# An accumulating load on the GpSimd queue, with its own semaphore, in the Pool start-up code

A Trainium2 kernel in raw Bass, reviewed for correctness before it was run.

## The reference

~~~python
import jax, jax.numpy as jnp
from jax import lax
import numpy as np
D_MODEL = 2048
BATCH = 1
SEQ = 512
DEPTH = 1
CHUNK = 64
W_A = D_MODEL // 2
W_B = D_MODEL // 2
D_MIX = W_A + W_B
H_A = 8
D_K = W_A // H_A
D_V = W_A // H_A
CONV_WIDTH = 31
N_IN = 4 * W_A + 3 * W_B
EPS = 1e-6
LB_FLOOR = 1e-30
kernel_name = "hgrn2_conformer_hybrid_trunk"
def rmsnorm(x, g):
    xf = x.astype(jnp.float32)
    y = xf * lax.rsqrt(jnp.mean(xf * xf, axis=-1, keepdims=True) + EPS)
    return (y * g.astype(jnp.float32)).astype(x.dtype)
def layernorm(x, g, b):
    xf = x.astype(jnp.float32)
    mu = jnp.mean(xf, axis=-1, keepdims=True)
    var = jnp.mean(jnp.square(xf - mu), axis=-1, keepdims=True)
    y = (xf - mu) * lax.rsqrt(var + EPS)
    return (y * g.astype(jnp.float32) + b.astype(jnp.float32)).astype(x.dtype)
def layer_lower_bounds(lb_logits):
    p = jax.nn.softmax(lb_logits.astype(jnp.float32), axis=0)
    return jnp.cumsum(p, axis=0) - p[0:1]
def hgrn2_mixer(q, fz, iv, lb, norm_g):
    B, T, _ = q.shape
    nc = T // CHUNK
    def heads(u, d):
        return u.astype(jnp.float32).reshape(B, nc, CHUNK, H_A, d).transpose(1, 0, 3, 2, 4)
    lb_h = lb.astype(jnp.float32).reshape(H_A, 1, D_K)
    zq = heads(q, D_K) * (D_K ** -0.5)
    zf = heads(fz, D_K)
    v = heads(iv, D_V)
    log_lb = jnp.log(jnp.maximum(lb_h, LB_FLOOR))
    log_f = jnp.logaddexp(log_lb, jnp.log1p(-lb_h) + jax.nn.log_sigmoid(zf))
    k = (1.0 - lb_h) * jax.nn.sigmoid(-zf)
    causal = jnp.tril(jnp.ones((CHUNK, CHUNK), dtype=bool))[:, :, None]
    def step(S, inp):
        qc, kc, vc, gc = inp
        b = jnp.cumsum(gc, axis=-2)
        diff = b[..., :, None, :] - b[..., None, :, :]
        decay = jnp.where(causal, jnp.exp(jnp.where(causal, diff, 0.0)), 0.0)
        scores = jnp.einsum('bhtk,bhtsk,bhsk->bhts', qc, decay, kc)
        o = jnp.einsum('bhts,bhsv->bhtv', scores, vc) \
            + jnp.einsum('bhtk,bhkv->bhtv', qc * jnp.exp(b), S)
        b_last = b[..., -1:, :]
        S_new = jnp.exp(b_last[..., 0, :])[..., None] * S \
            + jnp.einsum('bhsk,bhsv->bhkv', kc * jnp.exp(b_last - b), vc)
        return S_new, o
    S0 = jnp.zeros((B, H_A, D_K, D_V), jnp.float32)
    _, o = lax.scan(step, S0, (zq, k, v, log_f))
    o = o.transpose(1, 0, 3, 2, 4).reshape(B, T, H_A, D_V)
    o = o * lax.rsqrt(jnp.mean(o * o, axis=-1, keepdims=True) + EPS) * norm_g.astype(jnp.float32)
    return o.reshape(B, T, W_A).astype(q.dtype)
def conformer_conv(u, ug, dw_k, dw_b, ln_g, ln_b):
    a = u * jax.nn.sigmoid(ug)
    y = lax.conv_general_dilated(
        a, dw_k.astype(a.dtype)[:, None, :],
        window_strides=(1,), padding=[(CONV_WIDTH - 1, 0)],
        dimension_numbers=('NWC', 'WIO', 'NWC'), feature_group_count=W_B)
    y = y + dw_b.astype(y.dtype)
    y = layernorm(y, ln_g, ln_b)
    return jax.nn.silu(y)
def setup_inputs(seed: int = 0) -> dict:
    key = jax.random.key(seed)
    ks = jax.random.split(key, 12)
    f32 = jnp.float32
    x = jax.random.normal(ks[0], (BATCH, SEQ, D_MODEL), f32)
    pre_norm_g = 1.0 + 0.05 * jax.random.normal(ks[1], (DEPTH, D_MODEL), f32)
    post_norm_g = 1.0 + 0.05 * jax.random.normal(ks[2], (DEPTH, D_MODEL), f32)
    w_in = jax.random.normal(ks[3], (DEPTH, D_MODEL, N_IN), f32) * D_MODEL ** -0.5
    lb_logits = 0.5 * jax.random.normal(ks[4], (DEPTH, W_A), f32)
    hg_norm_g = 1.0 + 0.05 * jax.random.normal(ks[5], (DEPTH, D_V), f32)
    dw_kernel = jax.random.normal(ks[6], (DEPTH, CONV_WIDTH, W_B), f32) * CONV_WIDTH ** -0.5
    dw_bias = 0.02 * jax.random.normal(ks[7], (DEPTH, W_B), f32)
    conv_ln_g = 1.0 + 0.05 * jax.random.normal(ks[8], (DEPTH, W_B), f32)
    conv_ln_b = 0.02 * jax.random.normal(ks[9], (DEPTH, W_B), f32)
    w_out = jax.random.normal(ks[10], (DEPTH, D_MIX, D_MODEL), f32) * D_MIX ** -0.5
    return {"x": x, "pre_norm_g": pre_norm_g, "post_norm_g": post_norm_g, "w_in": w_in,
            "lb_logits": lb_logits, "hg_norm_g": hg_norm_g, "dw_kernel": dw_kernel,
            "dw_bias": dw_bias, "conv_ln_g": conv_ln_g, "conv_ln_b": conv_ln_b, "w_out": w_out}
def reference(x, pre_norm_g, post_norm_g, w_in, lb_logits, hg_norm_g, dw_kernel,
              dw_bias, conv_ln_g, conv_ln_b, w_out):
    lower_bounds = layer_lower_bounds(lb_logits)
    split_pts = [W_A, 2 * W_A, 3 * W_A, 4 * W_A, 4 * W_A + W_B, 4 * W_A + 2 * W_B]
    for l in range(DEPTH):
        h = rmsnorm(x, pre_norm_g[l])
        proj = jnp.einsum('btd,dn->btn', h, w_in[l].astype(h.dtype))
        q, fz, iv, gate_a, u, ug, gate_b = jnp.split(proj, split_pts, axis=-1)
        o_a = hgrn2_mixer(q, fz, iv, lower_bounds[l], hg_norm_g[l]) * jax.nn.silu(gate_a)
        o_b = conformer_conv(u, ug, dw_kernel[l], dw_bias[l], conv_ln_g[l], conv_ln_b[l]) \
            * jax.nn.silu(gate_b)
        mixed = jnp.concatenate([o_a, o_b], axis=-1)
        y = jnp.einsum('btm,md->btd', mixed, w_out[l].astype(mixed.dtype))
        x = x + rmsnorm(y, post_norm_g[l])
    return x
_drawn_inputs = setup_inputs
def setup_inputs(seed=0):
    import zlib
    import numpy as np
    out = dict(_drawn_inputs(seed))
    spreads = {}
    factors = {'dw_bias': 3.836, 'conv_ln_g': 2.777, 'conv_ln_b': 7.651}
    for name, (base, spread) in spreads.items():
        noise = np.random.default_rng([zlib.crc32(name.encode()), seed]).standard_normal(out[name].shape)
        drawn = base * np.exp(spread * noise) if base else spread * noise
        out[name] = __import__('jax').numpy.asarray(drawn.astype(out[name].dtype))
    for name, factor in factors.items():
        out[name] = (out[name] * factor).astype(out[name].dtype)
    return out
~~~

## The kernel before

This version passed the check below.

Parts that the change does not touch are left out, as marked.

~~~python
from contextlib import ExitStack
import concourse.bass as bass
from concourse import mybir
def build_layer(nc, x, pre_norm_g, post_norm_g, w_in, lb_logits, hg_norm_g, dw_kernel, dw_bias,
                conv_ln_g, conv_ln_b, w_out, out):
    fp32, fp32r, i8 = mybir.dt.float32, mybir.dt.float32r, mybir.dt.int8
    ALU, ACT, AX = mybir.AluOpType, mybir.ActivationFunctionType, mybir.AxisListType
    ds = bass.ds
    P = 128
    _, T, D = x.shape
    W_A = lb_logits.shape[1]
    W_B = dw_bias.shape[1]
    TAPS = dw_kernel.shape[1]
    H = W_A // P
    J = W_B // P
    KT = D // P
    HK = KT // 2
    TT = T // P
    UW = HK * P
    RING = 4
    EPS, LB_FLOOR = 1e-6, 1e-30
    Q_SCALE = float(P) ** -0.5
    LN2_50 = 34.657359027997264
    WARM = 20
    FIRST = (0, 2, 1, 3)
    AHEAD = 2
    CONV_T, HEAD_T = 3, 4
    CONV_U, HEAD_U = 2 * CONV_T, 2 * HEAD_T
    N_HEAD = J * CONV_U
    N_OUT = N_HEAD + H * HEAD_U
    CHUNKS = D // 512
    OUT_U = (W_A + W_B) // (2 * P)
    N_END = N_OUT + CHUNKS * OUT_U
    COL_Q, COL_F, COL_V, COL_GA = 0, W_A, 2 * W_A, 3 * W_A
    COL_U, COL_UG, COL_GB = 4 * W_A, 4 * W_A + W_B, 4 * W_A + 2 * W_B
    CONV_COLS = (COL_UG, COL_U)
    HEAD_COLS = (COL_F, COL_Q, COL_GB, COL_GA)
    VH = 4
    VW = VH * P
    VK = UW // VW
    GROUPS_V = J // VH
    LEVELS = {0: 64, 1: 32, 4: 4}
    MID_K, MID_Q = 2, 3
    WHOLE = 2
    RUN, GROUP = 8, 32
    GROUPS = P // GROUP
    MID_W = [GROUP - RUN * (i + 1) for i in range(3)]
    MID_AT = [GROUPS * sum(MID_W[:i]) for i in range(4)]
    MID = MID_AT[3]
    NEAR = 3 * P // 2
    NEAR_COPIES = 4
    MID_COPIES = 6
    COPIES = NEAR_COPIES + WHOLE + MID_COPIES + 1
    FOUR_MASK, TWO_MASK, NEAR_MASK = MID, MID + P // 2, MID + P
    HALF = T // 2
    PAIRS = [0, 1, 2] + [H // 2 + q for q in range(J // 2)] + [3]
    MIX_AT = [2 * q + r for q in PAIRS for r in range(2)]
    ctx = ExitStack()
    with ctx:
        def sb(name, shape, dt=fp32):
            return ctx.enter_context(nc.sbuf_tensor(name, shape, dt))
        def sems(names):
            return [ctx.enter_context(nc.semaphore(n)) for n in names.split()]
        h_hi = sb("h_hi", [P, KT * T], fp32r)
        h_lo = sb("h_lo", [P, KT * T], fp32r)
        w_raw = sb("w_raw", [P, RING * UW])
        w_hi = sb("w_hi", [P, RING * UW], fp32r)
        w_lo = sb("w_lo", [P, RING * UW], fp32r)
        mix = sb("mix", [P, KT * T])
        gates = sb("gates", [P, J * T])
        work = sb("work", [P, 20 * T + HALF])
        def part(n, k=1):
            return work[:, n * T:(n + k) * T]
        t1, t2, t3, t4 = (part(n) for n in range(4))
        bcum, key, qry, kmod = (part(n) for n in range(4, 8))
        lev = [part(8), part(9), part(10), work[:, 11 * T:12 * T + HALF], work[:, 12 * T + HALF:13 * T + HALF]]
        kdec, qdec, vals, probs, sgate, lnr, state = (
            work[:, n * T + HALF:(n + 1) * T + HALF] for n in range(13, 20))
        SQ_U = 6
        sq_slot = (SQ_U + 3) % RING
        sq_hi = w_hi[:, sq_slot * UW:sq_slot * UW + T]
        sq_lo = w_hi[:, sq_slot * UW + T:sq_slot * UW + 2 * T]
        PADW = TAPS - 1 + T
        apad = [work[:, 10 * T + r * PADW:10 * T + (r + 1) * PADW] for r in range(2)]
        glu = kdec
        grow = work[0:KT, 0:P]
        gcol = work[:, T:T + KT]
        stage = work[:, 4 * T:4 * T + 3 * P]
        ident = sb("ident", [P, P])
        ones = sb("ones", [P, P])
        ones_r = sb("ones_r", [P, P], fp32r)
        near = sb("near", [P, 3 * HALF])[:, :]
        near_even, near_odd, near_two = (near[:, n * HALF:(n + 1) * HALF] for n in range(3))
        mask = sb("mask", [P, NEAR_MASK + P], i8)
        NPAR = TAPS + 4
        par = sb("par", [P, NPAR * J + 1])
        par3 = par[:, 0:NPAR * J].rearrange("p (n j) -> p n j", j=J)
        HGC = NPAR * J
        tap = sb("tap", [P, 2 * (TAPS + 1)])
        lnp = sb("lnp", [P, 2])
        lbw = sb("lbw", [P, 4 * H])
        lbp = sb("lbp", [P, 3 * H])
        hcur = sb("hcur", [P, 3])
        ebl = sb("ebl", [P, TT])
        ssq = sb("ssq", [P, TT * CHUNKS])
        rst = sb("rst", [P, 2 * TT])
        epsb = sb("epsb", [P, 1])
        EPSB = epsb[:, 0:1]
        near_mask = mask[:, NEAR_MASK:]
        banks = ctx.enter_context(nc.psum_tensor("banks", [P, 8 * 512], fp32))
        def bank(n, k=1):
            return banks[:, n * 512:(n + k) * 512]
        def x_pair(th, k):
            return bank(2 + (k // 2) % 6)[:, (k % 2) * 2 * P:(k % 2 + 1) * 2 * P]
        def h_pair(h, th, k):
            return h[:, k * T + th * 2 * P:k * T + (th + 1) * 2 * P]
        LV0, LV1, XB, OB = bank(4), bank(5), bank(6), bank(7)
        (gain_in, par_in, res_in, stored) = sems("gain_in par_in res_in stored")
        x_in = sems("x_in0a x_in0b x_in1a x_in1b x_in2 x_in3")
        raw_in = sems("raw_in0 raw_in1 raw_in2 raw_in3")
        (hi_done, lo_done, unit_done) = sems("hi_done lo_done unit_done")
        (pool_c, ident_ready, masks_ready, par_t, par_ready, lb_v, lb_s) = sems(
            "pool_c ident_ready masks_ready par_t par_ready lb_v lb_s")
        (gain_t, gain_col, eps_ready, x_ss, x_rst, x_scaled, x_tr, x_hi, x_lo, x_sq, x_ln) = sems(
            "gain_t gain_col eps_ready x_ss x_rst x_scaled x_tr x_hi x_lo x_sq x_ln")
        (ug_s, ug_taken, glu_ready, u_taken, gb_taken, tap_ready, tap_done, ysum_done) = sems(
            "ug_s ug_taken glu_ready u_taken gb_taken tap_ready tap_done ysum_done")
        (mean_done, cen_done, csq_done, vacc_done, var_done, lnr_s) = sems(
            "mean_done cen_done csq_done vacc_done var_done lnr_s")
        (ln_x, ln_v, ln_s, ln_sig) = sems("ln_x ln_v ln_s ln_sig")
        (gate_taken, gate_s, gate_ls, gate_sig, gate_ready) = sems(
            "gate_taken gate_s gate_ls gate_sig gate_ready")
        (hc_ready, f_s, f_v, f_la, key_ready, q_taken, v_taken) = sems(
            "hc_ready f_s f_v f_la key_ready q_taken v_taken")
        (lev_d, lev_e, lev_ready, kdec_e, kdec_ready, qdec_e, qdec_ready, ebl_ready) = sems(
            "lev_d lev_e lev_ready kdec_e kdec_ready qdec_e qdec_ready ebl_ready")
        (lev_done, vals_ready, kt_done, kt_taken, probs_done) = sems(
            "lev_done vals_ready kt_done kt_taken probs_done")
        (st_done, st_v, o_done, osq_done, osq_hi, norm_done, rs_s, on_done, head_done) = sems(
            "st_done st_v o_done osq_done osq_hi norm_done rs_s on_done head_done")
        (mhi_done, mlo_done, y_mm, y_taken, y_sq, y_ssum, y_rs, y_out) = sems(
            "mhi_done mlo_done y_mm y_taken y_sq y_ssum y_rs y_out")
        block = ctx.enter_context(nc.Block())
        def cut(t, m, odd):
            return t.rearrange("p (g two m) -> p g two m", two=2, m=m)[:, :, odd, :]
        def mid(t, i, blocks=TT):
            t = t.rearrange("p (c x) -> p c x", c=blocks)[:, :, MID_AT[i]:MID_AT[i + 1]]
            return t.rearrange("p c (g w) -> p c g w", g=GROUPS)
        def after(t, i, blocks=TT):
            return t.rearrange("p (c g x) -> p c g x", c=blocks, g=GROUPS)[:, :, :, RUN * (i + 1):]
        def runs(t, m):
            return t.rearrange("p (g m) -> p g m", m=m)
        def every_block(m, blocks=TT):
            return m.rearrange("p (one t) -> p one t", one=1).broadcast_to([P, blocks, m.shape[1]])
        def out_parts(tt):
            w = 512 if tt == TT - 1 else D
            return [(a, a + w) for a in range(0, D, w)]
        def run_pairs(m):
            return [(2 * m * r, m * r) for r in range(P // (2 * m))]
        def x_tr_count(th, k):
            return k // 4 + 1 if th == 0 else KT // 4 + k // 4 + 1
        def held(eng, value):
            return value if isinstance(value, int) else eng.to_reg(value)
        @block.sync
        def _(sp):
            def load_unit(n, slot, src, width):
                sp.dma_start(w_raw[:, slot * UW:(slot + 1) * UW].rearrange("p (k c) -> p k c", c=width),
                             src.rearrange("(k p) c -> p k c", p=P)).then_inc(raw_in[slot], 16)
            def in_unit(n, slot, half, col):
                load_unit(n, slot, w_in[0, half * UW:(half + 1) * UW, ds(col, P)], P)
            def first_loads():
                for at, n in enumerate(FIRST):
                    in_unit(n, n, n % 2, CONV_COLS[n // 2])
                    if at >= 2:
                        x_load(at)
                par_loads()
            def conv_loads(j):
                for s in range(CONV_U):
                    n = CONV_U * j + s
                    if n < RING:
                        continue
                    sp.wait_ge(raw_in[n % RING], 16 * (n // RING))
                    sp.wait_ge(lo_done, FIRST.index(n - RING) + 1 if n < 2 * RING else n - RING + 1)
                    if s < 4:
                        in_unit(n, n % RING, s % 2, CONV_COLS[s // 2] + j * P)
                    else:
                        k = VK * (2 * (j % VH) + s - 4)
                        load_unit(n, n % RING, w_in[0, k * P:(k + VK) * P, ds(COL_V + j // VH * VW, VW)], VW)
            def x_load(tt):
                if tt < 2:
                    for half in range(2):
                        a, b = half * UW, (half + 1) * UW
                        sp.dma_start(mix[:, tt * D + a:tt * D + b], x[0, tt * P:(tt + 1) * P, a:b]).then_inc(x_in[2 * tt + half], 16)
                else:
                    sp.dma_start(mix[:, tt * D:(tt + 1) * D], x[0, tt * P:(tt + 1) * P, :]).then_inc(x_in[2 + tt], 16)
            def par_loads():
                dwr = dw_kernel[0].rearrange("w (j c) -> (w j) c", c=P)
                R1 = TAPS * J - P
                sp.dma_start(stage[:, 0:P], dwr[0:P, :]).then_inc(par_in, 16)
                sp.dma_start(stage[0:R1, P:2 * P], dwr[P:TAPS * J, :]).then_inc(par_in, 16)
                sp.dma_start(stage[R1:R1 + J, P:2 * P], dw_bias[0].rearrange("(j c) -> j c", c=P)).then_inc(par_in, 16)
                for n, v in enumerate((conv_ln_g, conv_ln_b, lb_logits)):
                    sp.dma_start(stage[n * J:(n + 1) * J, 2 * P:3 * P], v[0].rearrange("(j c) -> j c", c=P)).then_inc(par_in, 16)
                sp.dma_start(stage[3 * J:3 * J + 1, 2 * P:3 * P], hg_norm_g).then_inc(par_in, 16)
            x_load(0)
            x_load(1)
            first_loads()
            for j in range(J):
                conv_loads(j)
            with sp.Fori(0, H) as h:
                for u in range(HEAD_U):
                    n = N_HEAD + HEAD_U * h + u
                    cut_before = held(sp, n - RING + 1)
                    sp.wait_ge(raw_in[u % RING], 16)
                    sp.wait_ge(lo_done, cut_before)
                    in_unit(n, u % RING, u % 2, HEAD_COLS[u // 2] + h * P)
            with sp.Fori(0, CHUNKS) as c:
                for s in range(OUT_U):
                    n = N_OUT + OUT_U * c + s
                    cut_before = held(sp, n - RING + 1)
                    sp.wait_ge(raw_in[s % RING], 16)
                    sp.wait_ge(lo_done, cut_before)
                    load_unit(n, s % RING, w_out[0, 2 * P * PAIRS[s]:2 * P * (PAIRS[s] + 1), ds(c * 512, 512)], 512)
            parts = 0
            for tt in range(TT):
                for a, b in out_parts(tt):
                    parts += 1
                    sp.wait_ge(y_out, parts)
                    sp.dma_start(out[0, tt * P:(tt + 1) * P, a:b], mix[:, tt * D + a:tt * D + b]).then_inc(stored, 16)
            sp.wait_ge(stored, 16 * parts)
        @block.gpsimd
        def _(pool):
            g = nc.gpsimd
            count = [0]
            def link(ins):
                count[0] += 1
                ins.then_inc(pool_c, 1)
                pool.wait_ge(pool_c, count[0])
            link(g.memset(ones[:], 1.0))
            link(g.memset(ident[:], 1.0))
            g.affine_select(out=ident[:], in_=ident[:], pattern=[[-1, P]], compare_op=ALU.is_equal,
                            fill=0.0, base=0, channel_multiplier=1).then_inc(ident_ready, 1)
            link(g.memset(mask[:], 1))
            def lo_unit(n, s):
                if not (isinstance(n, int) and n < RING):
                    pool.wait_ge(hi_done, n + 1)
                a = slice(s * UW, (s + 1) * UW)
                g.tensor_tensor(w_lo[:, a], w_raw[:, a], w_hi[:, a].bitcast(fp32), ALU.subtract).then_inc(lo_done, 1)
            def mask_step(n, second):
                if n < 3:
                    w = mask[:, MID_AT[n]:MID_AT[n + 1]].rearrange("p (g w) -> p g w", g=GROUPS)
                    first, then = [[-GROUP, GROUPS], [0, MID_W[n]]], [[GROUP, GROUPS], [0, MID_W[n]]]
                    low, base = -RUN * n, RUN * (n + 1) - 1
                elif n < 5:
                    m, at = ((4, FOUR_MASK), (2, TWO_MASK))[n - 3]
                    w = mask[:, at:at + P // 2].rearrange("p (g m) -> p g m", m=m)
                    first, then = [[-2 * m, P // (2 * m)], [0, m]], [[2 * m, P // (2 * m)], [0, m]]
                    low, base = 0, m - 1
                else:
                    w = near_mask.rearrange("p (g m) -> p g m", m=2)
                    first, then = [[-2, P // 2], [0, 2]], [[2, P // 2], [1, 2]]
                    low, base = 0, 0
                if not second:
                    return g.affine_select(out=w, in_=w, pattern=first, compare_op=ALU.is_ge, fill=0.0, base=low,
                                           channel_multiplier=1)
                return g.affine_select(out=w, in_=w, pattern=then, compare_op=ALU.is_ge, fill=0.0, base=base,
                                       channel_multiplier=-1)
            PEEL = 3
            for at, n in enumerate(FIRST):
                pool.wait_ge(hi_done, at + 1)
                lo_unit(n, n)
            for n in range(RING, PEEL * RING):
                lo_unit(n, n % RING)
                if 4 <= n < 10:
                    link(mask_step(n - 4, False))
                    link(mask_step(n - 4, True))
            g.memset(probs, 0.0).then_inc(masks_ready, 1)
            with pool.Fori(PEEL, N_END // RING) as i:
                for s in range(RING):
                    lo_unit(RING * i + s, s)
        @block.scalar
        def _(act):
            A = nc.scalar.activation
            def hi_unit(n, slot, q, first=False, squares=None):
                act.wait_ge(raw_in[slot], 16 * (q + 1))
                if squares is not None:
                    act.wait_ge(norm_done, squares)
                if not first:
                    act.wait_ge(unit_done, n - RING + 1)
                a = slice(slot * UW, (slot + 1) * UW)
                A(w_hi[:, a], w_raw[:, a], ACT.Copy).then_inc(hi_done, 1)
            def softplus_of_abs(src, tmp, sem, base):
                A(tmp, src, ACT.Abs).then_inc(sem, 1)
                act.wait_ge(sem, base + 1)
                A(tmp, tmp, ACT.Exp, scale=-1.0).then_inc(sem, 1)
                act.wait_ge(sem, base + 2)
                A(tmp, tmp, ACT.Ln, bias=1.0).then_inc(sem, 1)
            nc.scalar.preload_act_table_set("natural_log_exp_and_others")
            act.dma_start(grow, pre_norm_g[0].rearrange("(k c) -> k c", c=P)).then_inc(gain_in, 16)
            def x_root(tt, sums):
                act.wait_ge(x_ss, sums)
                A(rst[:, tt:tt + 1], ssq[:, tt:tt + 1], ACT.Ln, scale=1.0 / D, bias=EPSB).then_inc(x_ln, 1)
                act.wait_ge(x_ln, tt + 1)
                A(rst[:, tt:tt + 1], rst[:, tt:tt + 1], ACT.Exp, scale=-0.5).then_inc(x_rst, 1)
            def x_stats_halves(tt):
                for half in range(2):
                    act.wait_ge(x_in[2 * tt + half], 16)
                    A(gates[:, half * UW:(half + 1) * UW], mix[:, tt * D + half * UW:tt * D + (half + 1) * UW], ACT.Square,
                      accum_out=ssq[:, 4 + 2 * tt + half:5 + 2 * tt + half]).then_inc(x_sq, 1)
                act.wait_ge(x_sq, 2 * tt + 2)
                A(ssq[:, tt:tt + 1], ssq[:, 4 + 2 * tt:5 + 2 * tt], ACT.Identity,
                  bias=ssq[:, 5 + 2 * tt:6 + 2 * tt]).then_inc(x_ss, 1)
                x_root(tt, tt + 1)
            def x_hi_part(th, k):
                act.wait_ge(x_tr, x_tr_count(th, k))
                A(h_pair(h_hi, th, k), x_pair(th, k), ACT.Copy, scale=gcol[:, k:k + 1]).then_inc(x_hi, 1)
            act.wait_ge(eps_ready, 1)
            x_stats_halves(0)
            x_stats_halves(1)
            hi_unit(0, 0, 0, first=True)
            act.wait_ge(gain_col, 1)
            for k in range(4):
                x_hi_part(0, k)
            hi_unit(2, 2, 0, first=True)
            for k in range(4, 12):
                x_hi_part(0, k)
            hi_unit(1, 1, 0, first=True)
            for k in range(12, KT):
                x_hi_part(0, k)
            hi_unit(3, 3, 0, first=True)
            act.wait_ge(x_in[5], 16)
            A(gates[:, D:2 * D], mix[:, 3 * D:4 * D], ACT.Square, accum_out=ssq[:, 3:4]).then_inc(x_ss, 1)
            x_root(2, 4)
            x_root(3, 4)
            for k in range(KT):
                x_hi_part(1, k)
            act.wait_ge(lb_v, 1)
            A(lbw[:, 0:H], lbw[:, 0:H], ACT.Exp).then_inc(lb_s, 1)
            act.wait_ge(lb_v, 5)
            A(lbp[:, 0:H], lbw[:, H:2 * H], ACT.Ln, scale=-1.0, bias=1.0).then_inc(lb_s, 1)
            A(lbw[:, 3 * H:4 * H], lbw[:, 2 * H:3 * H], ACT.Ln).then_inc(lb_s, 1)
            def take_v(i):
                act.wait_ge(unit_done, CONV_U * VH * (i + 1))
                for a in range(VH):
                    A(mix[:, (VH * i + a) * T:(VH * i + a + 1) * T].rearrange("p (c k) -> p c k", k=P),
                      bank(4, TT).rearrange("p (c n) -> p c n", n=512)[:, :, a * P:(a + 1) * P], ACT.Copy).then_inc(v_taken, 1)
            def conv_channel(j):
                for s in range(CONV_U):
                    n = CONV_U * j + s + AHEAD
                    if n >= RING:
                        hi_unit(n, n % RING, n // RING)
                    if s == 0 and j and j % VH == 0:
                        take_v(j // VH - 1)
                    if s == 2:
                        act.wait_ge(unit_done, CONV_U * j + 2)
                        if j:
                            act.wait_ge(u_taken, j)
                        softplus_of_abs(bank(0), glu, ug_s, 3 * j)
                    if s == 3:
                        act.wait_ge(ug_taken, j + 1)
                        A(glu, glu, ACT.Exp).then_inc(glu_ready, 1)
            for j in range(J):
                conv_channel(j)
            def ln_square(j):
                act.wait_ge(cen_done, J)
                if j >= 2:
                    act.wait_ge(vacc_done, j - 1)
                A((t1, t2)[j % 2], mix[:, (H + j) * T:(H + j + 1) * T], ACT.Square).then_inc(csq_done, 1)
            def ln_rstd():
                act.wait_ge(var_done, 1)
                A(lnr, bank(3), ACT.Ln, scale=1.0 / W_B, bias=EPSB).then_inc(lnr_s, 1)
                act.wait_ge(lnr_s, 1)
                A(lnr, lnr, ACT.Exp, scale=-0.5).then_inc(lnr_s, 1)
            def ln_tile(j, s):
                if s == 0:
                    act.wait_ge(gb_taken, j + 1)
                    act.wait_ge(ln_v, 7 * j + 2)
                    A(t3, t1, ACT.Abs).then_inc(ln_s, 1)
                    A(t4, gates[:, ds(j * T, T)], ACT.Abs).then_inc(ln_s, 1)
                    act.wait_ge(ln_s, 4 * j + 2)
                    A(part(2, 2), part(2, 2), ACT.Exp, scale=-1.0).then_inc(ln_s, 1)
                    act.wait_ge(ln_s, 4 * j + 3)
                    A(part(2, 2), part(2, 2), ACT.Ln, bias=1.0).then_inc(ln_s, 1)
                if s == 1:
                    act.wait_ge(ln_v, 7 * j + 5)
                    A(t3, t3, ACT.Exp).then_inc(ln_sig, 1)
            def own(h, u, first):
                base = N_HEAD + HEAD_U * h
                if u == 2:
                    act.wait_ge(unit_done, base + 2)
                    if not first:
                        act.wait_ge(head_done, h - 1) if not isinstance(h, int) or h > 1 else None
                    softplus_of_abs(bank(0), t1, f_s, 3 * h)
                if u == 3:
                    act.wait_ge(f_v, 8 * h + 2)
                    if not first:
                        act.wait_ge(kdec_ready, h)
                        act.wait_ge(qdec_ready, h)
                    A(key, t3, ACT.Exp, scale=-1.0, bias=hcur[:, 0:1]).then_inc(key_ready, 1)
                    A(t1, t2, ACT.Abs, bias=hcur[:, 2:3]).then_inc(f_la, 1)
                    act.wait_ge(f_la, 3 * h + 1)
                    A(t1, t1, ACT.Exp, scale=-1.0).then_inc(f_la, 1)
                    act.wait_ge(f_la, 3 * h + 2)
                    A(t1, t1, ACT.Ln, bias=1.0).then_inc(f_la, 1)
                if u == 4:
                    act.wait_ge(unit_done, base + 4)
                    if not first:
                        act.wait_ge(lev_done, 4 * h - 3)
                    A(near_odd, cut(bank(1), 1, 1)[:, :, 0], ACT.Copy, scale=Q_SCALE)
                    A(qry, bank(1), ACT.Copy, scale=Q_SCALE).then_inc(q_taken, 1)
                    for n in range(4):
                        act.wait_ge(lev_d, 7 * h + n + 1)
                        A(lev[n], lev[n], ACT.Exp).then_inc(lev_e, 1)
                if u == 5:
                    act.wait_ge(lev_d, 7 * h + 5)
                    A(lev[4], lev[4], ACT.Exp).then_inc(lev_e, 1)
                    act.wait_ge(lev_d, 7 * h + 6)
                    even_two = near.rearrange("p (x w) -> p x w", x=3)[:, 0::2, :]
                    A(even_two, even_two, ACT.Exp).then_inc(lev_e, 1)
                    act.wait_ge(lev_d, 7 * h + 7)
# ... lines 421 to 541 left out
        def _(dve):
            V = nc.vector
# ... lines 544 to 551 left out
            def x_lo_part(th, k):
                dve.wait_ge(x_hi, KT * th + 2 * (k // 2) + 2)
                V.scalar_tensor_tensor(h_pair(h_lo, th, k), x_pair(th, k), gcol[:, k:k + 1], h_pair(h_hi, th, k).bitcast(fp32),
                                       ALU.mult, ALU.subtract).then_inc(x_lo, 1)
            dve.wait_ge(ident_ready, 1)
            V.tensor_copy(ones_r[:, :], ones[:, :])
            dve.wait_ge(gain_t, 1)
# ... lines 559 to 565 left out
            V.tensor_tensor_reduce(gates[:, 0:D], mix[:, 2 * D:3 * D], mix[:, 2 * D:3 * D], scale=1.0, scalar=0.0,
                                   op0=ALU.mult, op1=ALU.add, accum_out=ssq[:, 2:3]).then_inc(x_ss, 1)
            x_scale(2)
            x_scale(3)
            for k in range(KT):
                x_lo_part(1, k)
            dve.wait_ge(par_t, 1)
            V.tensor_copy(par[:, :], bank(2)[:, 0:NPAR * J + 1]).then_inc(par_ready, 1)
            dve.wait_ge(par_ready, 1)
            lgt = par3[:, TAPS + 3, :]
            V.tensor_tensor(lbw[:, 0:H], lgt, lgt, ALU.subtract).then_inc(lb_v, 1)
            dve.wait_ge(lb_s, 1)
            V.reciprocal(lbw[:, H:2 * H], lbw[:, 0:H]).then_inc(lb_v, 1)
            dve.wait_ge(lb_v, 2)
            V.tensor_tensor(lbw[:, 0:H], lbw[:, 0:H], lbw[:, H:2 * H], ALU.mult).then_inc(lb_v, 1)
            dve.wait_ge(lb_v, 3)
            V.tensor_tensor(lbw[:, H:2 * H], lbw[:, 0:H], lbw[:, 0:H], ALU.subtract).then_inc(lb_v, 1)
            dve.wait_ge(lb_v, 4)
            V.tensor_scalar(lbw[:, 2 * H:3 * H], lbw[:, H:2 * H], LB_FLOOR, 2.0 ** 50, ALU.max, ALU.mult).then_inc(lb_v, 1)
            dve.wait_ge(lb_s, 3)
            V.tensor_scalar(lbp[:, H:2 * H], lbw[:, 3 * H:4 * H], LN2_50, None, ALU.subtract).then_inc(lb_v, 1)
            dve.wait_ge(lb_v, 6)
            V.tensor_tensor(lbp[:, 2 * H:3 * H], lbp[:, 0:H], lbp[:, H:2 * H], ALU.subtract).then_inc(lb_v, 1)
            def conv_taps(j, r, a, b):
                acc = bank(2 + r)
                tp = tap[:, r * (TAPS + 1):(r + 1) * (TAPS + 1)]
                for w in range(a, b):
                    src = apad[r][:, w:w + T]
                    if w == 0:
                        V.tensor_scalar(acc, src, tp[:, 0:1], tp[:, TAPS:TAPS + 1], ALU.mult, ALU.add).then_inc(tap_done, 1)
                    else:
                        dve.wait_ge(tap_done, TAPS * j + w)
                        dst = acc if w < TAPS - 1 else mix[:, ds((H + j) * T, T)]
                        V.scalar_tensor_tensor(dst, src, tp[:, w:w + 1], acc, ALU.mult, ALU.add).then_inc(tap_done, 1)
            def add_to_sum(j, first):
                dve.wait_ge(tap_done, TAPS * (j + 1))
# ... lines 602 to 604 left out
                else:
                    dve.wait_ge(ysum_done, j)
                    V.tensor_tensor(lnr, lnr, y, ALU.add).then_inc(ysum_done, 1)
            def finish_conv(j, r, s, first):
                a, b = ((11, 17), (17, 23), (23, 27), (27, TAPS))[s]
# ... lines 610 to 634 left out
            def centre():
                dve.wait_ge(mean_done, 1)
                for j in range(J):
                    y = mix[:, (H + j) * T:(H + j + 1) * T]
                    V.scalar_tensor_tensor(y, bank(2), -1.0 / W_B, y, ALU.mult, ALU.add).then_inc(cen_done, 1)
            def add_squares(j0, j1):
                for j in range(j0, j1):
                    dve.wait_ge(csq_done, j + 1)
                    sq = (t1, t2)[j % 2]
                    if j:
                        dve.wait_ge(vacc_done, j)
                        V.tensor_tensor(t3, t3, sq, ALU.add).then_inc(vacc_done, 1)
                    else:
                        V.tensor_copy(t3, sq).then_inc(vacc_done, 1)
            def ln_tile(j, s, first):
                y = mix[:, ds((H + j) * T, T)]
                gb = gates[:, ds(j * T, T)]
                if s == 0:
# ... lines 653 to 657 left out
                    dve.wait_ge(ln_x, j + 1)
                    V.tensor_scalar(t1, t1, lnp[:, 0:1], lnp[:, 1:2], ALU.mult, ALU.add).then_inc(ln_v, 1)
                if s == 1:
                    dve.wait_ge(ln_s, 4 * (j + 1))
                    V.scalar_tensor_tensor(t3, t1, 0.0, t3, ALU.min, ALU.subtract).then_inc(ln_v, 1)
                    V.scalar_tensor_tensor(t4, gb, 0.0, t4, ALU.min, ALU.subtract).then_inc(ln_v, 1)
                    dve.wait_ge(ln_v, 7 * j + 4)
                    V.tensor_tensor(t3, t3, t4, ALU.add).then_inc(ln_v, 1)
                    V.tensor_tensor(t2, t1, gb, ALU.mult).then_inc(ln_v, 1)
                if s == 2:
# ... lines 668 to 670 left out
            def own(h, u, first):
                base = N_HEAD + HEAD_U * h
                if u == 2:
# ... lines 674 to 677 left out
                    V.scalar_tensor_tensor(t2, bank(0), 0.0, t1, ALU.min, ALU.subtract).then_inc(f_v, 1)
                    V.scalar_tensor_tensor(t3, bank(0), 0.0, t1, ALU.max, ALU.add).then_inc(f_v, 1)
                if u == 3:
                    dve.wait_ge(f_la, 3 * h + 1)
                    dve.wait_ge(hc_ready, h + 1)
                    V.tensor_scalar(t2, t2, hcur[:, 0:1], hcur[:, 1:2], ALU.add, ALU.max).then_inc(f_v, 1)
                    dve.wait_ge(f_la, 3 * h + 3)
                    dve.wait_ge(f_v, 8 * h + 3)
                    V.tensor_tensor(t2, t2, t1, ALU.add).then_inc(f_v, 1)
                    dve.wait_ge(f_v, 8 * h + 4)
                    if not first:
                        dve.wait_ge(qdec_e, h)
                    for c in range(TT):
                        v = slice(c * P, (c + 1) * P)
                        V.tensor_tensor_scan(bcum[:, v], ones[:, :], t2[:, v], 0.0, ALU.mult, ALU.add).then_inc(f_v, 1)
                    dve.wait_ge(f_v, 8 * h + 8)
                    level_diffs(0, 4)
# ... lines 695 to 746 left out
            def take_scores(g, k, src):
                if k:
                    copied = held(dve, COPIES * g + k)
                    dve.wait_ge(masks_ready, 1)
                    dve.wait_ge(probs_done, copied)
                if k < NEAR_COPIES:
# ... lines 753 to 785 left out
            def late(g, u, first, last=False):
# ... lines 787 to 792 left out
                if 1 <= u <= 4:
                    scored = held(dve, 4 * g + u)
                    used = held(dve, g)
                    dve.wait_ge(masks_ready, 1)
                    dve.wait_ge(lev_done, scored)
                    if u == 1 and not first:
# ... lines 799 to 802 left out
                if u == 4:
# ... lines 804 to 808 left out
                    for c in range(1, TT - 1):
                        dve.wait_ge(st_v, (TT - 1) * g + c)
                        V.scalar_tensor_tensor(state[:, c * P:(c + 1) * P], state[:, (c - 1) * P:c * P], ebl[:, c:c + 1],
                                               XB[:, c * P:(c + 1) * P], ALU.mult, ALU.add).then_inc(st_v, 1)
                if u == SQ_U and not last:
                    dve.wait_ge(osq_hi, g + 1)
# ... lines 815 to 821 left out
            for u in range(HEAD_U):
# ... lines 823 to 827 left out
                if u >= 6:
                    add_squares(J // 2 * (u - 6), J // 2 * (u - 5))
            dve.wait_ge(masks_ready, 1)
            def head_rest(h, first):
                for u in range(HEAD_U):
# ... lines 833 to 869 left out
            for tt in range(TT):
                dve.wait_ge(y_sq, TT * (CHUNKS - 1) + tt + 1)
                V.tensor_reduce(rst[:, TT + tt:TT + tt + 1], ssq[:, tt * CHUNKS:(tt + 1) * CHUNKS], AX.X, ALU.add).then_inc(y_ssum, 1)
                take_y(CHUNKS - 1, tt)
                dve.wait_ge(y_rs, 2 * (tt + 1))
                dve.wait_ge(y_taken, TT * (CHUNKS - 1) + tt + 1)
                for a, b in out_parts(tt):
                    y = mix[:, tt * D + a:tt * D + b]
                    V.scalar_tensor_tensor(y, y, rst[:, tt:tt + 1], work[:, 4 * T + tt * D + a:4 * T + tt * D + b],
                                           ALU.mult, ALU.add).then_inc(y_out, 1)
        @block.tensor
        def _(pe):
            mm = nc.tensor.matmul
            pe.wait_ge(ident_ready, 1)
            def keep_warm(n):
                for _ in range(n):
# ... lines 886 to 934 left out
            for n in range(RING):
# ... lines 936 to 942 left out
                if n == 1:
# ... lines 944 to 947 left out
                    nc.tensor.transpose(bank(2)[:, 2 * P:2 * P + last], stage[0:last, 2 * P:3 * P],
                                        ident[0:last, 0:last]).then_inc(par_t, 1)
            def project(n, slot, half, b):
                pe.wait_ge(lo_done, n + 1)
# ... lines 952 to 989 left out
            def slot(g, u, first, last=False):
                if u == 0:
# ... lines 992 to 994 left out
                    for c in range(TT):
                        lv = (LV0, LV1)[c // 2][:, (c % 2) * NEAR:(c % 2 + 1) * NEAR]
                        ins = mm(lv.rearrange("p (x w) -> p x w", x=3), kmod[:, c * P:(c + 1) * P],
                                 near.rearrange("p (x c w) -> p x c w", x=3, c=TT)[:, :, c, :], start=True, stop=True)
                    ins.then_inc(lev_done, 1)
                if 1 <= u <= 3:
# ... lines 1001 to 1110 left out
_INS = ["x", "pre_norm_g", "post_norm_g", "w_in", "lb_logits", "hg_norm_g", "dw_kernel", "dw_bias",
        "conv_ln_g", "conv_ln_b", "w_out"]
def kernel(**inputs):
# ... lines 1114 to 1118 left out
    for name in _INS:
        a = np.ascontiguousarray(inputs[name])
        arrays[f"in_{name}"] = a
        args.append(nc.dram_tensor(f"in_{name}", a.shape, mybir.dt.from_np(a.dtype), kind="ExternalInput").ap())
    shape = inputs["x"].shape
    args.append(nc.dram_tensor("out_y", shape, mybir.dt.float32, kind="ExternalOutput").ap())
# ... lines 1125 to 1128 left out
~~~

## The change

During Pool's set-up, before it starts producing low-order weight halves, a GpSimd-issued DMA brings a 128 by 512 block of `x` into the first 512 columns of `near` using the DMA engines' inline add. A new semaphore, `pool_t`, tracks completion, and Pool waits for the full count of 16 before going on. `near` has no other use until the first head, so the transfer sits in an idle buffer and the rest of the pipeline keeps its order and counts.

~~~diff
--- before.py
+++ after.py
@@ -118,10 +118,10 @@
         (gain_in, par_in, res_in, stored) = sems("gain_in par_in res_in stored")
         x_in = sems("x_in0a x_in0b x_in1a x_in1b x_in2 x_in3")
         raw_in = sems("raw_in0 raw_in1 raw_in2 raw_in3")
         (hi_done, lo_done, unit_done) = sems("hi_done lo_done unit_done")
-        (pool_c, ident_ready, masks_ready, par_t, par_ready, lb_v, lb_s) = sems(
-            "pool_c ident_ready masks_ready par_t par_ready lb_v lb_s")
+        (pool_t, pool_c, ident_ready, masks_ready, par_t, par_ready, lb_v, lb_s) = sems(
+            "pool_t pool_c ident_ready masks_ready par_t par_ready lb_v lb_s")
         (gain_t, gain_col, eps_ready, x_ss, x_rst, x_scaled, x_tr, x_hi, x_lo, x_sq, x_ln) = sems(
             "gain_t gain_col eps_ready x_ss x_rst x_scaled x_tr x_hi x_lo x_sq x_ln")
         (ug_s, ug_taken, glu_ready, u_taken, gb_taken, tap_ready, tap_done, ysum_done) = sems(
             "ug_s ug_taken glu_ready u_taken gb_taken tap_ready tap_done ysum_done")
@@ -240,8 +240,10 @@
             link(g.memset(ident[:], 1.0))
             g.affine_select(out=ident[:], in_=ident[:], pattern=[[-1, P]], compare_op=ALU.is_equal,
                             fill=0.0, base=0, channel_multiplier=1).then_inc(ident_ready, 1)
             link(g.memset(mask[:], 1))
+            pool.dma_start(near[:, 0:512], x[0, 0:128, 0:512], accum_op=ALU.add).then_inc(pool_t, 16)
+            pool.wait_ge(pool_t, 16)
             def lo_unit(n, s):
                 if not (isinstance(n, int) and n < RING):
                     pool.wait_ge(hi_done, n + 1)
                 a = slice(s * UW, (s + 1) * UW)
~~~

## The check

The check is the build for the chip, then a run in the instruction-level simulator with its race detector on. The run must end, and the outputs must be finite and agree with the reference within bounds. The ways it can end:

A. it passes
B. a data race: two accesses to the same memory (SBUF, PSUM or DRAM) that nothing orders, a PSUM bank conflict among them
C. a semaphore race: a wait that different increments can meet, or an increment or clear that is not ordered with a wait and can change what the wait sees
D. deadlock or hang: instructions wait on each other for ever, whether the build finds the cycle, the simulator stops, or the run times out
E. NaN or inf turns up in an output or on the way
F. wrong values: finite, but they differ from the reference by more than the check allows
G. a read of memory that was never written or still holds another tile's data, or an access out of bounds
H. the build refuses the kernel: no space, an operand or instruction that the hardware rules do not allow, or a check of the builder such as low-precision accumulation
I. the chip stops the program with an error

## The review, before the run

**Least trusted place: the destination's previous contents.** The line is `pool.dma_start(near[:, 0:512], x[0, 0:128, 0:512], accum_op=ALU.add)`. With `accum_op` set this is a read-modify-write: the DMA reads `near`, adds `x` and writes back. The Trainium skill's DMA page says an accumulate reads its destination and writes it later.

`near` is its own allocation, `sb("near", [P, 3 * HALF])`, and is not a view of `work`. Before this point Pool has written only `ones`, `ident` and `mask`. The visible writers of `near` belong to the heads:
- ACT's `A(near_odd, cut(bank(1), 1, 1)[:, :, 0], ACT.Copy, scale=Q_SCALE)` in `own`, u == 4.
- The level differences for `near_even` and `near_two`, followed by `A(even_two, even_two, ACT.Exp)`.

All of these come after the whole convolution phase. No memset of `near` appears in the code shown. The DMA therefore reads 128 x 512 fp32 values that nothing has written. In the simulator they are NaN, and NaN + x is NaN.

**Would the damage reach the output?** Probably not. Columns 0:256 are `near_even` and 256:512 are `near_odd`. The previous version passed with `near` starting as NaN, so each head must rewrite both before use. The outcome rests on whether the simulator objects at the DMA itself, either to the unwritten read or to the non-finite result. A silent pass is possible if it only inspects final outputs.

**Ordering of the DMA against later writers of `near`: safe.** `pool.wait_ge(pool_t, 16)` holds Pool until the data has landed. Every `lo_unit` follows in Pool's program and increments `lo_done`. PE's `project` waits `pe.wait_ge(lo_done, n + 1)`, and ACT's `own` waits `act.wait_ge(unit_done, base + 4)` before touching `near_odd`. DVE's head work sits behind the same chain.

**Source: safe.** `x` is a DRAM input that is only read. Other loads of it do not conflict.

**Semaphores: safe.** `pool_t` has one increment of 16 and one wait for 16. It shares nothing with `pool_c`, whose `link` count is unchanged because the DMA does not go through `link`. The unpacking tuple and name string both grow to eight, in the same order. The named total goes from 95 to 96, well under 256.

**Deadlock: none found.** The DMA depends on no other engine. Pool is delayed by one transfer of 256 KiB, and the waiters on `lo_done` are only postponed.

**Shapes and dtype: safe.** HALF = 256, so `near` is 768 columns wide and 0:512 is in bounds. The source is 128 x 512 fp32 and D = 2048. Dtypes match, so there is no cast.

**Engine legality: likely fine.** The skill's DMA page ties accumulation to the GpSimd software path, which is the one used. The destination is SBUF, with one 2 KiB run per partition. Each element is named once, so the DMA does not overlap itself.

**Space: safe.** The listed SBUF tensors total about 207.6 KiB per partition, just inside the roughly 208 KiB left after the descriptor scratch. The change adds no tensor.

**PSUM and numerics:** no bank is touched. The reference arithmetic is unchanged if the stale contents are fully overwritten.

The one suspicion no line closes is the accumulate's read of unwritten `near`. A plain copy, or a memset of `near[:, 0:512]` waited on before the DMA, would close it.

Chances: A 0.22, B 0.03, C 0.01, D 0.02, E 0.24, F 0.01, G 0.40, H 0.06, I 0.01.

Forecast: G

## The result

The version read memory that it had not written, or went out of bounds.

~~~text
RuntimeError: Attempt to read data for sbuf tensor near (id: 17) accessed memory that's uninitialized
~~~

## The repair

A later version passed the same check. Against the failing version:

~~~diff
--- before.py
+++ after.py
@@ -235,18 +235,19 @@
             def link(ins):
                 count[0] += 1
                 ins.then_inc(pool_c, 1)
                 pool.wait_ge(pool_c, count[0])
             link(g.memset(ones[:], 1.0))
             link(g.memset(ident[:], 1.0))
             g.affine_select(out=ident[:], in_=ident[:], pattern=[[-1, P]], compare_op=ALU.is_equal,
                             fill=0.0, base=0, channel_multiplier=1).then_inc(ident_ready, 1)
             link(g.memset(mask[:], 1))
+            link(g.memset(near[:, 0:512], 0.0))
             pool.dma_start(near[:, 0:512], x[0, 0:128, 0:512], accum_op=ALU.add).then_inc(pool_t, 16)
             pool.wait_ge(pool_t, 16)
             def lo_unit(n, s):
                 if not (isinstance(n, int) and n < RING):
                     pool.wait_ge(hi_done, n + 1)
                 a = slice(s * UW, (s + 1) * UW)
                 g.tensor_tensor(w_lo[:, a], w_raw[:, a], w_hi[:, a].bitcast(fp32), ALU.subtract).then_inc(lo_done, 1)
             def mask_step(n, second):
                 if n < 3:
~~~

## Why

The fault is in this added line: `pool.dma_start(near[:, 0:512], x[0, 0:128, 0:512], accum_op=ALU.add).then_inc(pool_t, 16)`. With `accum_op=ALU.add` the destination is also an input. The DMA reads 128 rows of 512 columns of `near`, adds the block of `x`, and writes the sum back.

`near` is its own allocation, `sb("near", [P, 3 * HALF])`, and shares no bytes with `work` or `mix`. Before the DMA, Pool writes `ones`, `ident` and `mask` only. The writers of `near` in the code printed belong to the heads, for example `A(near_odd, cut(bank(1), 1, 1)[:, :, 0], ACT.Copy, scale=Q_SCALE)`. That line waits on `act.wait_ge(unit_done, base + 4)`, which lies after the whole convolution phase.

The order of events is short:
1. Pool finishes `link(g.memset(mask[:], 1))`.
2. Pool issues the accumulating DMA.
3. The DMA reads `near[:, 0:512]`, which nothing has written.
4. The simulator stops with "Attempt to read data for sbuf tensor near (id: 17) accessed memory that's uninitialized".

The message names the tensor but not the instruction. The two neighbouring versions settle which read it was. The version before the change passed, so its other reads of `near` all follow a write. The change adds one access to `near`, and the repair initialises exactly the columns that access reads.

The repair adds one line, `link(g.memset(near[:, 0:512], 0.0))`. The memset writes every element of `near` that the DMA reads. `link` then makes Pool wait on `pool_c` for the memset to complete before it issues the DMA, so the order is explicit. The accumulate now computes 0 + x. This cures the undefined read and does not merely silence the check, because the sum is now well defined.

`count[0]` rises by one for the later `link` calls. Each of those waits for its own new count, so they still match. Columns 512 to 767, which are `near_two`, are left unwritten, and the DMA does not touch them.

`pool.wait_ge(pool_t, 16)` is unchanged and had no part in the fault. It orders what comes after the DMA and says nothing about what the DMA reads. The extended semaphore tuple and the later code also have no part in it.

A plain DMA without `accum_op` would remove the read of the destination as well (not run).

The evidence does not settle what would have followed had the simulator let the read through. The heads appear to overwrite these columns before they use them, since the earlier version passed with `near` uninitialised at the start. On that reading the output would have been unharmed, but no run shows it.

## On a chip

Probably only the checker objects: on a chip the DMA would add `x` to whatever bytes SBUF held and leave undefined values in `near`, but the heads write those columns before reading them. This rests on the DMA page of the Trainium skill, which says an accumulate reads its destination and writes it later, and on the earlier version passing although no printed line initialises `near` before the heads; no chip run is shown.

## The review in hindsight

The review was right in both cause and letter. The deciding step was to treat the destination as an input: "With `accum_op` set this is a read-modify-write: the DMA reads `near`, adds `x` and writes back." It then listed what Pool had written by that point and found that `near` was not among it. It also named a memset of `near[:, 0:512]`, waited on before the DMA, as a cure, which is what the repair does.

It kept harm to the output apart from an objection at the read. It argued from the earlier pass that the heads rewrite the columns, and gave the largest share, 0.40, to the read itself. It left 0.24 on a non-finite result and 0.22 on a silent pass, and the run showed the refusal at the read.

"No memset of `near` appears in the code shown" could have been made firmer. In the code printed, Pool waits only on its own `pool_c` before the DMA, so an initialisation by another engine in the lines left out would have had nothing ordering it first.

## What to carry to other kernels

When a DMA gains an accumulate op, count its destination as a read as well as a write. Find the line that writes every element of that destination first, and the wait that orders that write before the DMA is issued. A completion wait placed after the DMA does not help with what it reads. A buffer that later code overwrites before use can still fail the check at this first read.
